# A change to a kernel

A Trainium2 kernel in raw Bass. Each change is traced through the code before it is run; then its result is given, and at the end why.

## The inputs

From the reference program:

~~~python
D_MODEL = 1024
BATCH = 1
SEQ = 256
DEPTH = 2
EPS = 1e-6
GRID_W = 64
D_MIX = D_MODEL
HEAD_DIM = 64
ATT_HEADS = (D_MIX // 2) // HEAD_DIM
ATT_KV_HEADS = 2
ATT_GROUP = ATT_HEADS // ATT_KV_HEADS
ATT_WIDTH = ATT_HEADS * HEAD_DIM
KV_WIDTH = ATT_KV_HEADS * HEAD_DIM
ATT_SCALE = HEAD_DIM ** -0.5
Q_BLOCK = 128
ROPE_THETA = 10000.0
ROPE_AXIS_DIM = HEAD_DIM // 2
HGRN_WIDTH = D_MIX // 4
HGRN_DK = 64
HGRN_DV = 64
HGRN_HEADS = HGRN_WIDTH // HGRN_DV
HGRN_CHUNK = 16
CONV_WIDTH = D_MIX - ATT_WIDTH - HGRN_WIDTH
CONV_KERNEL = 31
CONV_PAD = (CONV_KERNEL - 1) // 2
D_FF = 4 * D_MODEL
IN_COLS = ATT_WIDTH + 2 * KV_WIDTH + 5 * HGRN_WIDTH + 2 * CONV_WIDTH
N_A_LAYERS = DEPTH // 2
N_B_LAYERS = DEPTH - N_A_LAYERS
DN_ALPHA = (2.0 * DEPTH) ** 0.25
DN_BETA = (8.0 * DEPTH) ** -0.25
LN_EPS = 1e-5
HEAD_NORM_EPS = 1e-6
MIX_WIDTH = D_MODEL
MEM_LEN = 256
MEM_HEADS = 4
MEM_HEAD_DIM = D_MODEL // 16
MEM_WIDTH = MEM_HEADS * MEM_HEAD_DIM
GLA_HEADS = 4
GLA_GATE_RANK = 16
def setup_inputs(seed=0):
    out = dict(first_inputs(seed))
    for name, value in second_inputs(seed + 1).items():
        if name != "x":
            out[name + "_2"] = value
    return out
def setup_inputs(seed=0):
    import zlib
    import numpy as np
    out = dict(_drawn_inputs(seed))
    spreads = {}
    factors = {'q_norm': 5.952,
     'k_norm': 6.797,
     'conv_ln_b': 4.442,
     'a_b_gate_2': 8.0,
     'a_norm_g_2': 21.918}
    for name, (base, spread) in spreads.items():
        noise = np.random.default_rng([zlib.crc32(name.encode()), seed]).standard_normal(out[name].shape)
        drawn = base * np.exp(spread * noise) if base else spread * noise
        out[name] = jnp.asarray(drawn.astype(out[name].dtype))
    for name, factor in factors.items():
        out[name] = (out[name] * factor).astype(out[name].dtype)
    return out
~~~

## The kernel

This version passes the check below. Parts that the changes do not touch are left out, as marked.

~~~python
from contextlib import ExitStack
import numpy as np
import concourse.bass as bass
from concourse import mybir
F32 = mybir.dt.float32
BF16 = mybir.dt.bfloat16
F32R = mybir.dt.float32r
I32 = mybir.dt.int32
U32 = mybir.dt.uint32
ALU = mybir.AluOpType
ACT = mybir.ActivationFunctionType
AX = mybir.AxisListType
P = 128
TOK = 256
TT = TOK // P
D = 1024
KT = D // P
# ... lines 18 to 29 left out
MEM_H = 4
SLOT_H = 6
GROUPS = 3
# ... lines 33 to 39 left out
PAIRS = KEYS // 2
# ... lines 41 to 48 left out
N_MIX2, N_WQ, N_DENSE, N_SHARED = [11, 10], 8, 2 * PAIRS, 6
N_SECOND = [m + N_OUT + N_WQ + N_DENSE for m in N_MIX2]
HP_FIRST = [N_MEM + l * N_FIRST for l in range(DEPTH)]
HP_SHARED = N_MEM + DEPTH * N_FIRST + N_SECOND[0]
HP_SECOND = [N_MEM + DEPTH * N_FIRST, HP_SHARED + N_SHARED]
HP_DENSE = [HP_SECOND[l] + N_MIX2[l] + N_OUT + N_WQ for l in range(DEPTH)]
# ... lines 55 to 77 left out
    def mark(self, ins, s=None, n=1):
# ... lines 79 to 82 left out
    def step(self, ins, s=None):
        s = self.own if s is None else s
        self.eng.wait_ge(s, self.mark(ins, s))
def build(nc, stream, x_in, mem_in, const_in, par_in, lb_in, par2_in, wg2_in, mask_in, rows_in, sk_in, out):
    ctx = ExitStack()
    with ctx:
        sems = {}
        def sem(name):
            if name not in sems:
                sems[name] = ctx.enter_context(nc.semaphore(name))
            return sems[name]
# ... lines 94 to 110 left out
        X = at("x", [P, TT, D])
# ... lines 112 to 140 left out
        XS = at("xs", [P, TT, D], off=r1)
# ... lines 142 to 150 left out
        XS2 = at("xs2", [P, TT, D], off=mix0 + 65536 + 6144)
# ... lines 152 to 163 left out
        ROWS = at("rows", [P, 2, D])
# ... lines 165 to 193 left out
        QD = at("qd", [P, GROUPS * SLOT_H, TOK])
        KD = at("kd", [P, SLOT_H, TOK])
        VD = at("vd", [P, TT, 768])
        DM = at("dm", [P, TT, GROUPS * TOK])
        S3 = at("s3", [P, 2, GROUPS * TOK])
# ... lines 199 to 245 left out
        x_scr = nc.dram_tensor("x_scratch", [P, TT, D], F32).ap()
        PS = [ctx.enter_context(nc.psum_tensor(f"lin{i}", [P, 512], F32)) for i in range(4)]
        M = [ctx.enter_context(nc.psum_tensor(f"m{i}", [P, 512], F32)) for i in range(4)]
        UB = [PS[0:4], [M[1], M[2], M[3], PS[0]]]
# ... lines 250 to 261 left out
        def evicted(eng, i, it=0):
            eng.wait_ge(bank_free[i % 4], reads_before(i) + 1 + it)
# ... lines 264 to 282 left out
        def attention_act(act, a, g0, heads, scale, dst, part, PM=PM, PT=PT, between=lambda n: None, panel=lambda n: None):
# ... lines 284 to 291 left out
            for n in range(heads):
# ... lines 293 to 297 left out
                for qt in range(2):
                    ins = act.activation(PM[:, g % 2, qt, :], M[g % 2][:, 256 * qt:256 * qt + 256], ACT.Exp,
                                         scale=scale, bias=SMALL[:, c + 2 + qt:c + 3 + qt], accum_out=SMALL[:, c + 4 + qt:c + 5 + qt])
# ... lines 301 to 309 left out
        def _(act):
# ... lines 311 to 317 left out
            def hi_to(n):
                while nxt[0] < min(n, N_HP):
                    hi(nxt[0])
                    nxt[0] += 1
# ... lines 322 to 336 left out
            def rms_rows(junk):
                for tt in range(TT):
                    a.step(act.activation(junk[:, tt, :], X[:, tt, :], ACT.Square, accum_out=SMALL[:, tt:tt + 1]))
                rstd(SMALL[:, 2:4], SMALL[:, 0:2], D, EPS, sem("row_rstd"))
# ... lines 341 to 346 left out
            hi_to(2)
# ... lines 348 to 350 left out
            for l in range(DEPTH):
                hi_to(2 * l + 4)
                if l > 0:
                    act.wait_ge(sem("kvm_stored"), 16 * l)
                for i in (2 * l, 2 * l + 1):
                    act.wait_ge(hp_used, i + 1)
                    act.activation(KVM[:, 512 * (i % 2):512 * (i % 2) + 512], PS[i % 4][:], ACT.Copy).then_inc(bank_free[i % 4], 1)
                evicted(act, 2 * l)
                evicted(act, 2 * l + 1)
                act.dma_start(mem_scr[l], KVM[:]).then_inc(sem("kvm_stored"), 16)
            act.wait_ge(sem("x_loaded"), 16)
            for l in range(DEPTH):
                h0 = HP_FIRST[l]
                if l > 0:
                    for u in range(4):
                        evicted(act, h0 - 4 + u)
                rms_rows(XS)
                hi_to(h0 + 3)
# ... lines 369 to 373 left out
                for u in range(N_IN):
                    hi_to(h0 + u + 4)
                    i = h0 + u
                    act.wait_ge(hp_used, i + 1)
                    b = PS[i % 4]
# ... lines 379 to 390 left out
                    if u in (2, 3, 6):
                        evicted(act, i)
# ... lines 393 to 396 left out
                hi_to(h0 + N_IN + N_OUT)
# ... lines 398 to 410 left out
                rstd(XX[:, 1, 0:256], PS[1][:, 256:512], 256, EPS, sem("crs_ready"))
                act.wait_ge(sem("hss_done"), l + 1)
                rstd(TB[:], PS[2][:], HEAD, EPS)
# ... lines 414 to 427 left out
                hi_to(h1 + 2)
                for u in range(4):
                    evicted(act, h1 - 4 + u)
                rms_rows(XS2)
                hi_to(h1 + 3)
                xh_evict(2 + 2 * l, lambda k: par(l, "norm_mlp", k))
                with act.Fori(0, N_UP // 4) as it:
                    for u in range(4):
# ... lines 436 to 438 left out
                        act.activation(RB[:, u % 2, :], PS[(h1 + u) % 4][:], ACT.Relu).then_inc(bank_free[(h1 + u) % 4], 1)
                        evicted(act, h1 + u, it)
# ... lines 441 to 443 left out
                hi_to(h1 + N_UP + N_DOWN + 2)
            for l in range(DEPTH):
                s0 = HP_SECOND[l]
                act.wait_ge(sem("x_ready"), 2 * l + 1)
                act.wait_ge(hp_used, HP_SHARED if l > 0 else s0)
                for dst_, src_ in [(ROWS[:], rows_in[2 * l].partition_broadcast(P)), (KVL[:], mem_scr[l])] + \
                        ([(WG2[96:112, :], wg2_in), (P2[:], par2_in)] if l == 0 else [(DM[:], mask_in)]):
                    act.dma_start(dst_, src_).then_inc(sem(f"mix_loaded{l}"), 16)
                hi_to(HP_SHARED + 2 if l > 0 else s0 + 3)
                xh_evict(5 + 2 * l)
                if l > 0:
                    for u in range(N_SHARED):
                        hi_to(HP_SHARED + u + 4)
                        i = HP_SHARED + u
                        act.wait_ge(hp_used, i + 1)
                        b = PS[i % 4]
# ... lines 460 to 464 left out
                def mixing_panel(u):
                    hi_to(s0 + u + 4)
                    i = s0 + u
                    act.wait_ge(hp_used, i + 1)
                    b = PS[i % 4]
                    if l == 0 and u >= 5:
                        t, j = (GV, u - 5) if u < 8 else (GR, u - 8)
                        ins = act.activation(t[:, :, 256 * j:256 * j + 256], b[:].rearrange("p (t n) -> p t n", t=2), ACT.Copy)
                    else:
                        t = (QM if u == 4 else GQ[:, 2 * u:2 * u + 2, :] if u < 2 else GK[:, 2 * u - 4:2 * u - 2, :]) if l == 0 \
                            else QM if u == 0 else QD[:, 2 * u - 2:2 * u, :]
                        ins = act.activation(flat(t[:] if t is QM else t), b[:], ACT.Copy)
                    ins.then_inc(bank_free[i % 4], 1)
                k96 = slice(0, GLA_K)
                if l == 0:
                    for u in range(4):
                        mixing_panel(u)
                    act.wait_ge(sem("gpre_read"), 1)
                    act.wait_ge(sem("mix_loaded0"), 64)
                    for h in range(4):
                        ins = act.activation(EXA[k96, h, :], M[h // 2][k96, 256 * (h % 2):256 * (h % 2) + 256], ACT.Abs, bias=P2[k96, h:h + 1])
                    a.step(ins)
                    a.step(act.activation(flat(EXB[k96]), flat(EXA[k96]), ACT.Exp, scale=-1.0))
                    a.step(act.activation(flat(EXA[k96]), flat(EXB[k96]), ACT.Ln, bias=1.0), sem("lsig_ready"))
                    mixing_panel(4)
                    act.wait_ge(sem("cum_ready"), 1)
                    a.mark(act.activation(flat(EXA[k96]), flat(B[k96]), ACT.Exp, scale=1.0 / 16))
                    a.mark(act.activation(flat(EXB[k96]), flat(B[k96]), ACT.Exp, scale=-1.0 / 16))
                    a.mark(act.activation(flat(KE[k96]), flat(KE[k96]), ACT.Exp, scale=1.0 / 16))
                    a.step(act.activation(BL[k96], B[k96].rearrange("p h (n c) -> p (h n) c", c=GLA_C)[:, :, GLA_C - 1], ACT.Exp, scale=1.0 / 16), sem("gexp_ready"))
                    mixing_panel(5)
                else:
                    mixing_panel(0)
                p0 = 6 if l == 0 else 1
# ... lines 499 to 511 stand in the diff
                    a.step(ins, sem("ker_ready"))
                    a.step(act.activation(flat(RG[:]), flat(GR[:]), ACT.Exp, scale=-1.0))
                    sigmoid(flat(RG[:]), sem("rsig_ready"))
                    for ch in range(4):
                        rows = slice(64 * (ch % 2), 64 * (ch % 2) + 64)
                        act.wait_ge(sem("oc_done"), ch + 1)
                        for j in range(2):
                            ins = act.activation(GO[rows, ch // 2, 384 * j:384 * j + 384], M[2 + j][rows, 0:384], ACT.Copy)
                        a.step(ins, sem("go_ready"))
                    act.wait_ge(sem("gss_ready"), 1)
                    rstd(SMALL[:, 48:56], SMALL[:, 48:56], GLA_V, EPS, sem("grs_ready"))
                    act.wait_ge(sem("got_done"), 1)
                    for kt in range(6):
                        ins = act.activation(XH[:, kt, :], M[kt // 2][:, 256 * (kt % 2):256 * (kt % 2) + 256], ACT.Copy, scale=P2[:, 4 + kt:5 + kt])
                        if kt % 2 == 1:
                            a.mark(ins, sem("mix_high0"))
                else:
# ... lines 529 to 534 stand in the diff
                        act.wait_ge(sem("dnb_ready"), n + 1)
                        c = 48 + 2 * (n % 2)
                        a.mark(act.activation(S3[:, n % 2, :], S3[:, n % 2, :], ACT.Exp, scale=KEYS ** -0.5, bias=SMALL[:, c:c + 1],
                                              accum_out=SMALL[:, c + 1:c + 2]), sem("dexp_ready"))
                        if n >= 3 and n % 2 == 1:
# ... lines 540 to 548 stand in the diff
                rstd(SMALL[:, 60:62], SMALL[:, 56:60].rearrange("p (t k) -> p t k", k=2)[:, :, 1], 1, LN_EPS, sem("ln_rstd"))
                def head_scores(h):
                    act.wait_ge(sem("keysc_done"), PH * l + h + 1)
                    a.mark(act.activation(SC[:, :, 2 * h:2 * h + 2, :], M[h % 4][:].rearrange("p (t s k) -> p t s k", t=TT, s=2), ACT.Copy), sem("keysc_ready"))
                act.wait_ge(sem("x_ready"), 2 * l + 2)
                act.dma_start(x_scr, X[:]).then_inc(sem("x_spilled"), 16)
                act.dma_start(SK[:], sk_in[l]).then_inc(sem("keys_loaded"), 16)
                hi_to(w0 + 3)
                xh_evict(6 + 2 * l)
                for u in range(N_WQ):
                    hi_to(w0 + u + 4)
                    i = w0 + u
                    act.wait_ge(hp_used, i + 1)
                    act.activation(flat(QP[:, 2 * u:2 * u + 2, :]), PS[i % 4][:], ACT.Copy).then_inc(bank_free[i % 4], 1)
                    if u >= 1:
                        head_scores(u - 1)
                head_scores(PH - 1)
                d0 = w0 + N_WQ
                for s in range(AHEAD):
                    hi_to(d0 + s + 4)
                    act.wait_ge(hp_used, d0 + s + 1)
                    act.activation(HA[:, s, :], PS[s % 2][:], ACT.Copy).then_inc(sem("ahead_copied"), 1)
# ... lines 571 to 583 left out
                def table_copy(q, k, it=0, per=2):
                    n = t0 + STEPS * q + k
                    act.wait_ge(sem("table_done"), n + 1 + it * per)
                    act.activation(G[q % 2][:, :, bass.ds(it * (per * TPS) + TPS * k, TPS)].rearrange("p b t -> p t b"),
                                   PS[2 + k % 2][:].rearrange("p (t b) -> p t b", b=BC), ACT.Copy).then_inc(sem("table_ready"), 1)
                def gelu(s, it=0):
                    act.wait_ge(hp_used, d0 + u_at(s) + 1 + it * 4)
                    act.wait_ge(sem("al_ready"), s00 + s - 1 + it * 2)
                    act.activation(GE[:, s % 2, :], PS[s % 2][:], ACT.Gelu).then_inc(sem("ge_ready"), 1)
# ... lines 593 to 637 left out
                hi_to(d0 + N_DENSE + 2)
                act.wait_ge(sem("ln_var"), 2 * l + 2)
                rstd(SMALL[:, 60:62], SMALL[:, 56:60].rearrange("p (t k) -> p t k", k=2)[:, :, 1], 1, LN_EPS, sem("ln_rstd"))
        def attention_dve(dve, v, g0, heads, scale, PM=PM, between=lambda n: None):
# ... lines 642 to 647 left out
            def head_scale(n):
# ... lines 649 to 652 left out
                for qt in range(2):
                    ins = dve.tensor_scalar(PM[:, g % 2, qt, :], PM[:, g % 2, qt, :], SMALL[:, c + 6 + qt:c + 7 + qt], None, ALU.mult)
# ... lines 655 to 662 left out
        def _(dve):
# ... lines 664 to 668 left out
            def lo_to(n):
                while nxt[0] < min(n, N_HP):
                    lo(nxt[0])
                    nxt[0] += 1
# ... lines 673 to 688 left out
            def residual(h):
                for u in range(4):
                    i = h + u
                    if u >= 2:
                        lo_to(h + 4 + u - 1)
                    dve.wait_ge(hp_used, i + 1)
                    xv = X[:, :, 256 * u:256 * u + 256]
                    dve.tensor_tensor(xv, xv, PS[i % 4][:].rearrange("p (t n) -> p t n", t=2), ALU.add).then_inc(bank_free[i % 4], 1)
                for u in range(4):
                    evicted(dve, h + u)
# ... lines 699 to 703 left out
            v.step(dve.tensor_tensor(LBS[:, 8:12], LBS[:, 0:4], LBS[:, 4:8], ALU.add))
# ... lines 705 to 707 left out
            v.step(dve.tensor_tensor(LBS[:, 4:8], LBS[:, 4:8], LBS[:, 0:4], ALU.add))
            lb4 = [LB[:, l, :, :, 0].rearrange("p a b -> p a b") for l in range(DEPTH)]
            p4 = [LBS[:, 4 * l:4 * l + 4].rearrange("p (a b) -> p a b", b=2) for l in range(DEPTH)]
            for l in range(DEPTH):
                v.step(dve.tensor_tensor(lb4[l], p4[l], p4[0], ALU.subtract))
                v.step(dve.tensor_scalar(LB[:, l, :, :, 1], lb4[l], -1.0, 1.0, ALU.mult, ALU.add))
            dve.memset(UP[:], 0.0).then_inc(sem("hid_ready"), 2)
            lo_to(2)
            xl_evict(0)
            lo_to(4)
            for l in range(DEPTH):
                h0 = HP_FIRST[l]
                if l == 0:
                    lo_to(h0 + 2)
                norm_rows(XS, 2 * l + 1)
                xl_evict(1 + 2 * l, lambda k: par(l, "norm_mix", k))
                lo_to(h0 + 7)
                dve.wait_ge(sem("gates_ready"), 3 * l + 2)
                for d in range(2):
                    for ht in range(2):
                        c = slice(256 * ht, 256 * ht + 256)
                        lb, om = LB[:, l, d, ht, 0:1], LB[:, l, d, ht, 1:2]
                        v.mark(dve.tensor_scalar(F[:, d, c], E[:, d, c], om, lb, ALU.mult, ALU.add))
                        v.step(dve.tensor_scalar(KG[:, d, c], E[:, d, c], -1.0, 1.0, ALU.mult, ALU.add))
                        v.step(dve.tensor_scalar(KG[:, d, c], KG[:, d, c], om, None, ALU.mult))
                lo_to(h0 + 9)
                evicted(dve, h0 + 1)
                dve.wait_ge(sem("vt_ready"), l + 1)
                v.step(dve.memset(ACC[:], 0.0))
                def conv_gate():
                    evicted(dve, h0 + 5)
# ... lines 739 to 748 left out
                def lag_sum(value):
                    count, here = value
                    dve.wait_ge(sem("dve_step"), count)
                    return v.mark(dve.tensor_tensor(v16(ACC[:])[:, :, here], v16(ACC[:])[:, :, here], v16(TB[:])[:, :, here], ALU.add))
                for n in range(2 * CHUNK):
# ... lines 754 to 757 left out
                    lo_to(h0 + (9 if n < 2 else 10 if n < 9 else N_IN + N_OUT))
# ... lines 759 to 781 left out
                for ct in range(2):
                    c = slice(256 * ct, 256 * ct + 256)
                    v.step(dve.tensor_scalar(AC[:, c], M[2][:, c], par(l, "cb", ct), None, ALU.add), sem("cy0_ready"))
                keys_end, decays = [XX[:, 0, :], TB[:]], [SCN, W]
                for d in range(2):
# ... lines 787 to 797 left out
                    v.step(dve.tensor_tensor_scan(o, back[0], back[1], 0.0, ALU.mult, ALU.add))
# ... lines 799 to 805 left out
                for d in range(2):
# ... lines 807 to 809 left out
                    for n, tt in enumerate((0, 1) if d == 0 else (1, 0)):
                        dve.wait_ge(sem("u_done"), 8 * l + 4 * d + 2 * n + 2)
                        for c in range(8) if d == 0 else range(7, -1, -1):
                            ch = 8 * tt + c
                            to = ch + 1 if d == 0 else ch - 1
                            if 0 <= to < NCH:
                                for ht in range(2):
                                    dve.wait_ge(sem("dve_step"), last[ht])
                                    last[ht] = v.mark(dve.scalar_tensor_tensor(
                                        out=ST[d][:, ht, to, :], in0=ST[d][:, ht, ch, :], scalar=dec[:, ht, ch:ch + 1],
                                        in1=UB[d][2 * n + ht][:, 64 * c:64 * c + 64], op0=ALU.mult, op1=ALU.add))
                    dve.wait_ge(sem("dve_step"), last[1])
                    v.step(dve.memset(SMALL[:, 41:42], 0.0), sem("state_ready"))
                for i in (7, 8, 9):
                    evicted(dve, h0 + i)
                v.step(dve.tensor_tensor(flat(QK2[:]), flat(QK[:]), flat(QK[:]), ALU.mult), sem("qsq_ready"))
                dve.wait_ge(sem("csum_done"), l + 1)
                for ct in range(2):
                    c = slice(256 * ct, 256 * ct + 256)
                    v.step(dve.scalar_tensor_tensor(out=W[:, c], in0=PS[1][:, 0:256], scalar=-1.0 / 256, in1=AC[:, c], op0=ALU.mult, op1=ALU.add))
# ... lines 830 to 837 left out
                v.step(dve.tensor_tensor(ACC[:], ACC[:], M[0][:], ALU.add))
# ... lines 839 to 844 left out
                v.step(dve.tensor_tensor(flat(QK[:]), flat(QK[:]), flat(QK3[:]), ALU.add), sem("qk_ready"))
                def mix_low(a, b, n):
                    dve.wait_ge(sem("mixh_ready"), n)
                    v.step(dve.tensor_tensor(flat(XL[:, a:b, :]), flat(MIXF[:, a:b, :]), flat(XH[:, a:b, :].bitcast(F32)), ALU.subtract), sem("mixl_ready"))
                def other_outputs(n):
# ... lines 850 to 857 left out
                    elif n == 2:
                        dve.wait_ge(sem("crs_ready"), l + 1)
                        for ct in range(2):
# ... lines 861 to 863 left out
                            ins = dve.tensor_scalar(AC[:, c], W[:, c], par(l, "lnb", ct), None, ALU.add)
# ... lines 865 to 871 left out
                    elif n == 7:
                        mix_low(4, 8, 2 * l + 1)
                lo_to(h0 + N_IN + N_OUT)
                attention_dve(dve, v, 8 * l, 8, HEAD ** -0.5, between=other_outputs)
                mix_low(0, 4, 2 * l + 2)
# ... lines 877 to 880 left out
                lo_to(h1 + 3)
# ... lines 882 to 893 left out
                lo_to(h1 + N_UP + N_DOWN + 2)
                residual(h1 + N_UP + N_DOWN - 4)
            STATS = SMALL[:, 64:112].rearrange("p (t c k) -> p t c k", t=TT, k=6)
            def layer_norm(n, chunks):
# ... lines 898 to 905 left out
                for tt in range(TT):
                    ins = dve.scalar_tensor_tensor(out=X[:, tt, :], in0=X[:, tt, :], scalar=SMALL[:, 60 + tt:61 + tt], in1=ROWS[:, 1, :],
                                                   op0=ALU.mult, op1=ALU.add)
# ... lines 909 to 925 left out
            for l in range(DEPTH):
                s0 = HP_SECOND[l]
                xl_evict(5 + 2 * l)
                lo_to(HP_SHARED + 2 if l > 0 else s0 + 3)
                if l == 0:
                    lo_to(s0 + 7)
                    dve.wait_ge(sem("mix_loaded0"), 64)
                    dve.wait_ge(sem("gpre_done"), 1)
                    for h in range(4):
                        ins = dve.tensor_scalar(LG[k96, h, :], M[h // 2][k96, 256 * (h % 2):256 * (h % 2) + 256], P2[k96, h:h + 1], 0.0, ALU.add, ALU.min)
                    v.step(ins, sem("gpre_read"))
                    v.step(dve.tensor_copy(flat(SM[:]).rearrange("p (n c) -> p n c", c=GLA_C), cst("gscan").unsqueeze(1).to_broadcast([P, 16, GLA_C])))
                    dve.wait_ge(sem("lsig_ready"), 1)
                    v.step(dve.tensor_tensor(flat(LG[k96]), flat(LG[k96]), flat(EXA[k96]), ALU.subtract))
                    v.step(dve.tensor_tensor_scan(flat(B[k96]), flat(SM[k96]), flat(LG[k96]), 0.0, ALU.mult, ALU.add))
                    bc = B[k96].rearrange("p h (n c) -> p (h n) c", c=GLA_C)
                    v.step(dve.tensor_tensor(KE[k96].rearrange("p h (n c) -> p (h n) c", c=GLA_C),
                                             bc[:, :, GLA_C - 1].unsqueeze(2).to_broadcast([GLA_K, 16, GLA_C]), bc, ALU.subtract), sem("cum_ready"))
                    lo_to(s0 + 8)
                    dve.wait_ge(sem("gexp_ready"), 1)
                    v.mark(dve.tensor_tensor(flat(KE[k96]), flat(KE[k96]), flat(GK[k96]), ALU.mult))
                    v.mark(dve.tensor_tensor(flat(KTD[k96]), flat(EXB[k96]), flat(GK[k96]), ALU.mult))
                    v.step(dve.scalar_tensor_tensor(out=flat(QTD[k96]), in0=flat(GQ[k96]), scalar=GLA_K ** -0.5, in1=flat(EXA[k96]),
                                                    op0=ALU.mult, op1=ALU.mult), sem("gqk_ready"))
# ... lines 950 to 961 stand in the diff
                                                    op0=ALU.mult, op1=ALU.min))
                    v.step(dve.scalar_tensor_tensor(out=ATT[:], in0=cm, scalar=-3.0e38, in1=ATT[:], op0=ALU.mult, op1=ALU.max), sem("gattm_ready"))
                    for ch in range(3):
                        dve.wait_ge(sem("uc_done"), ch + 1)
                        for h in range(4):
                            u_ = M[h // 2][k96, GLA_V * (h % 2):GLA_V * (h % 2) + GLA_V]
                            if ch == 0:
                                ins = dve.tensor_copy(STA[k96, h, :], u_)
                            else:
                                ins = dve.scalar_tensor_tensor(out=STA[k96, h, :], in0=STA[k96, h, :], scalar=BL[k96, 4 * h + ch:4 * h + ch + 1],
                                                               in1=u_, op0=ALU.mult, op1=ALU.add)
                        v.step(ins, sem("sta_ready"))
                    dve.wait_ge(sem("rsig_ready"), 1)
                    v.step(dve.tensor_tensor(flat(RG[:]), flat(RG[:]), flat(GR[:]), ALU.mult))
                    dve.wait_ge(sem("go_ready"), 4)
                    v.step(dve.tensor_tensor(flat(GO2[:]), flat(GO[:]), flat(GO[:]), ALU.mult))
                    v.step(dve.tensor_reduce(SMALL[:, 48:56], GO2[:].rearrange("p t (h c) -> p (t h) c", h=4), AX.X, ALU.add), sem("gss_ready"))
                    dve.wait_ge(sem("grs_ready"), 1)
                    v.step(dve.tensor_tensor(flat(GO[:]), flat(GO[:]), flat(RG[:]), ALU.mult))
                    go = GO[:].rearrange("p t (h c) -> p (t h) c", h=4)
                    v.step(dve.tensor_tensor(go, go, SMALL[:, 48:56].unsqueeze(2).to_broadcast([P, 8, GLA_V]), ALU.mult), sem("gon_ready"))
                else:
# ... lines 984 to 994 stand in the diff
                    def slot_sum(n):
                        dve.wait_ge(sem("dexp_ready"), n + 1)
                        if n >= 4 and n % 2 == 0:
                            dve.wait_ge(sem("dpt_done"), n // 2 - 1)
                        c = 49 + 2 * (n % 2)
                        o = PD[:, (n // 2) % 2, n % 2, :]
                        v.mark(dve.reciprocal(SMALL[:, 53:54], SMALL[:, c:c + 1]))
# ... lines 1002 to 1009 stand in the diff
                lo_to(s0 + N_MIX2[l] + 3)
                if l == 0:
                    for kt in range(6):
                        if kt % 2 == 0:
                            dve.wait_ge(sem("mix_high0"), kt // 2 + 2)
                        v.mark(dve.scalar_tensor_tensor(out=XL[:, kt, :], in0=M[kt // 2][:, 256 * (kt % 2):256 * (kt % 2) + 256], scalar=P2[:, 4 + kt:5 + kt],
# ... lines 1016 to 1022 stand in the diff
                lo_to(w0)
                for u in range(4):
                    i = s0 + N_MIX2[l] + u
                    if u >= 2:
                        lo_to(w0 + u - 1)
                    dve.wait_ge(hp_used, i + 1)
                    xv = X[:, :, 256 * u:256 * u + 256]
                    dve.scalar_tensor_tensor(out=xv, in0=xv, scalar=DN_ALPHA, in1=PS[i % 4][:].rearrange("p (t n) -> p t n", t=2),
                                             op0=ALU.mult, op1=ALU.add).then_inc(bank_free[i % 4], 1)
                    evicted(dve, i)
                    for tt in range(TT):
                        ins = dve.bn_stats(STATS[:, tt, u, :], X[:, tt, 256 * u:256 * u + 256])
                v.step(ins)
                layer_norm(2 * l + 1, 4)
                xl_evict(6 + 2 * l)
                lo_to(w0 + 3)
                d0 = w0 + N_WQ
                if l == 0:
                    v.step(dve.tensor_copy(IOT[:], cst("iota").unsqueeze(2).to_broadcast([P, KEYS, TPS])))
                for h in range(PH):
                    lo_to(min(w0 + h + 6, d0))
# ... lines 1044 to 1048 left out
                for tt in range(TT):
                    two = TS[:, tt].rearrange("p (h s) k -> p h s k", s=2)
                    for a0, a1, b1, c0 in ((0, FULL, TOPK, 0), (FULL, TOPK, NARROW, FULL * TOPK)):
                        shape = [P, PH, a1 - a0, b1]
                        ins = dve.tensor_tensor(CD[:, tt, :, c0:c0 + (a1 - a0) * b1].rearrange("p h (i j) -> p h i j", j=b1),
                                                two[:, :, 0, a0:a1].unsqueeze(3).to_broadcast(shape),
                                                two[:, :, 1, 0:b1].unsqueeze(2).to_broadcast(shape), ALU.add)
# ... lines 1056 to 1069 left out
                v.step(dve.tensor_tensor(JF[:].rearrange("p s g k -> p s (g k)"), BF[:, 0:2, :], BF[:, 2:4, :], ALU.add))
                for side in range(2):
# ... lines 1072 to 1075 left out
                    for n in (8, 4, 2):
                        v.step(dve.tensor_tensor(EQ[:, :, 0:n, :], EQ[:, :, 0:n, :], EQ[:, :, n:2 * n, :], ALU.add))
                    v.step(dve.tensor_tensor(SEL[:, side].rearrange("p t (h k) -> p (t h) k", k=TOPK), EQ[:, :, 0, :], EQ[:, :, 1, :], ALU.add))
                dve.wait_ge(sem("gx_ready"), l + 1)
                v.step(dve.tensor_reduce(GSUM[:], GX[:], AX.X, ALU.add))
# ... lines 1081 to 1090 left out
                lo_to(d0 + AHEAD + 3)
# ... lines 1092 to 1149 left out
                lo_to(d0 + N_DENSE + 2)
                dve.wait_ge(sem("f_done"), l + 1)
                dve.wait_ge(sem("x_back"), 32 * (l + 1))
                for tt in range(TT):
                    for n in range(2):
                        xv = X[:, tt, 512 * n:512 * n + 512]
                        ins = dve.scalar_tensor_tensor(out=xv, in0=xv, scalar=DN_ALPHA, in1=M[2 * tt + n][:], op0=ALU.mult, op1=ALU.add)
# ... lines 1157 to 1165 left out
        def _(pool):
            p = Steps(pool, sem("pool_step"))
            pool.wait_ge(sem("cst_loaded"), 48)
            for l in range(DEPTH):
                h0 = HP_FIRST[l]
                evicted(pool, h0)
# ... lines 1172 to 1184 left out
        def _(pe):
# ... lines 1186 to 1201 left out
            def half(i, modes, it=0, hh=XH, hl=XL, k0=0, first=True, last=True, between=lambda c: None, inst=None):
# ... lines 1203 to 1206 left out
                s, b = i % SLOTS, PS[i % 4]
# ... lines 1208 to 1230 left out
            def attention_pe(g0, heads, q, k, val, part, PM=PM, PT=PT, panel=lambda n: None):
                def scores(n):
# ... lines 1233 to 1235 left out
                    for qt in range(2):
                        ins = pe.matmul(M[g % 2][:, 256 * qt:256 * qt + 256], q(n)[:, P * qt:P * qt + P], k(n), start=True, stop=True)
# ... lines 1238 to 1241 left out
                for n in range(heads):
# ... lines 1243 to 1246 left out
                    for kt in range(2):
                        for qt in range(2):
                            ins = pe.transpose(M[2][:, 256 * kt + P * qt:256 * kt + P * qt + P], PM[:, g % 2, qt, P * kt:P * kt + P], cst("ident"))
# ... lines 1250 to 1264 left out
            for l in range(DEPTH):
# ... lines 1266 to 1280 left out
                evicted(pe, h0)
# ... lines 1282 to 1305 left out
                for u in range(N_IN - 4, N_IN):
                    evicted(pe, h0 + u)
# ... lines 1308 to 1315 left out
                def from_states(d):
                    pe.wait_ge(sem("state_ready"), 2 * l + d + 1)
                    for ht in range(2):
                        for ch in range(NCH):
                            for j in range(2):
# ... lines 1321 to 1324 left out
                                started.add(j)
                    ins.then_inc(sem("inter_done"), 1)
                def over_channels(ready, src, c0, done):
                    pe.wait_ge(sem(ready), 2 * (l + 1))
                    for ct in range(2):
                        ins = pe.matmul(PS[1][:, c0:c0 + 256], cst("ones"), src[:, 256 * ct:256 * ct + 256], start=(ct == 0), stop=(ct == 1))
# ... lines 1331 to 1351 left out
                pe.matmul(PS[2][:], cst("blk"), XX[:, 0, :], start=True, stop=True).then_inc(sem("hss_done"), 1)
# ... lines 1353 to 1369 left out
            for l in range(DEPTH):
                s0 = HP_SECOND[l]
# ... lines 1372 to 1374 left out
                        half(HP_SHARED + u, "cc" if u < 3 else "rr", inst=7 if u == 0 else None)
                def mixing_panel(u):
                    half(s0 + u, "rr" if l == 0 and u >= 5 else "cc", inst=5 if l == 0 and u == 0 else None)
                if l == 0:
                    for u in range(4):
                        mixing_panel(u)
                    evicted(pe, s0)
                    pe.wait_ge(sem("mix_loaded0"), 64)
                    for h in range(4):
                        ins = pe.matmul(M[h // 2][k96, 256 * (h % 2):256 * (h % 2) + 256], WG2[96:112, GLA_K * h:GLA_K * h + GLA_K],
                                        GQ[96:112, 0, :], start=True, stop=True, tile_position=(96, 0))
                    ins.then_inc(sem("gpre_done"), 1)
                    mixing_panel(4)
                    mixing_panel(5)
                    pe.wait_ge(sem("lsig_ready"), 1)
                else:
                    mixing_panel(0)
                    pe.wait_ge(sem("mix_loaded1"), 48)
                evicted(pe, s0 + (4 if l == 0 else 0))
                p0 = 6 if l == 0 else 1
                attention_pe(16 + 4 * l, MEM_H, lambda n: QM[64 * (n % 2):64 * (n % 2) + 64, n // 2, :],
# ... lines 1396 to 1407 stand in the diff
                            ins = pe.transpose(M[2 + tt][:, GLA_K * h:GLA_K * h + GLA_K], KE[k96, h, P * tt:P * tt + P], cst("ident")[k96, k96])
                    ins.then_inc(sem("ket_done"), 1)
                    for h in range(4):
                        for ch in range(4):
                            c = slice(GLA_C * ch, GLA_C * ch + GLA_C)
                            a_ = GLA_C * (2 * h + ch // 2)
                            ins = pe.matmul(M[0][64 * (ch % 2):64 * (ch % 2) + 64, a_:a_ + GLA_C], KTD[k96, h, c], QTD[k96, h, c], start=True, stop=True)
                    ins.then_inc(sem("gatt_done"), 1)
                    pe.wait_ge(sem("gattm_ready"), 1)
                    pe.wait_ge(sem("ker_ready"), 1)
                    for ch in range(4):
                        r, tt = slice(64 * (ch % 2), 64 * (ch % 2) + 64), ch // 2
                        if ch >= 1:
                            pe.wait_ge(sem("sta_ready"), ch)
                            pe.wait_ge(sem("go_ready"), ch)
                        for h in range(4):
                            o = M[2 + h // 2][r, GLA_V * (h % 2):GLA_V * (h % 2) + GLA_V]
                            ins = pe.matmul(o, ATT[r, 2 * h + tt, :], GV[r, tt, GLA_V * h:GLA_V * h + GLA_V], start=True, stop=(ch == 0))
                            if ch > 0:
                                ins = pe.matmul(o, QTD[k96, h, GLA_C * ch:GLA_C * ch + GLA_C], STA[k96, h, :], start=False, stop=True)
                        ins.then_inc(sem("oc_done"), 1)
                        if ch < 3:
                            for h in range(4):
                                ins = pe.matmul(M[h // 2][k96, GLA_V * (h % 2):GLA_V * (h % 2) + GLA_V], KER[r, tt, GLA_K * h:GLA_K * h + GLA_K],
                                                GV[r, tt, GLA_V * h:GLA_V * h + GLA_V], start=True, stop=True)
                            ins.then_inc(sem("uc_done"), 1)
                    pe.wait_ge(sem("gon_ready"), 1)
                    for kt in range(6):
                        for tt in range(TT):
                            c = 256 * (kt % 2) + P * tt
                            ins = pe.transpose(M[kt // 2][:, c:c + P], GO[:, tt, P * kt:P * kt + P], cst("ident"))
# ... lines 1439 to 1450 stand in the diff
                    slot_scores(1)
                    for sl in range(SLOT_H):
                        if sl + 1 < SLOT_H:
                            slot_scores(2 * sl + 2)
                            slot_scores(2 * sl + 3)
                        pe.wait_ge(sem("dsm_ready"), 2 * sl + 2)
                        if sl >= 1:
                            pe.wait_ge(sem("dpt_ready"), sl)
                        for kt in range(2):
# ... lines 1460 to 1465 stand in the diff
                        for kt in range(2):
                            ins = pe.matmul(M[3][:, 0:256], VD[:, kt, P * sl:P * sl + P], PTD[:, kt, :], start=(kt == 0), stop=(kt == 1))
                        ins.then_inc(sem("dpv_done"), 1)
                    pe.wait_ge(sem("do_ready"), SLOT_H)
                    pe.wait_ge(sem("dsc_read"), 2 * SLOT_H)
                pe.wait_ge(sem("mix2l_ready"), l + 1)
                for u in range(N_OUT):
                    half(s0 + N_MIX2[l] + u, "rr")
                w0 = s0 + N_MIX2[l] + N_OUT
                transposes(6 + 2 * l, X, lambda: pe.wait_ge(sem("x_ready"), 2 * l + 2))
                def head_scores(h):
                    evicted(pe, w0 + h)
                    if h >= 4:
                        pe.wait_ge(sem("keysc_ready"), PH * l + h - 3)
                    for tt in range(TT):
                        for side in range(2):
                            c = 256 * tt + P * side
                            ins = pe.matmul(M[h % 4][:, c:c + P], QP[:, 2 * h + side, P * tt:P * tt + P], SK[:, side, :], start=True, stop=True)
                    ins.then_inc(sem("keysc_done"), 1)
                pe.wait_ge(sem("keys_loaded"), 16 * (l + 1))
                for u in range(N_WQ):
# ... lines 1487 to 1492 left out
                def expert_in(s, it=0):
# ... lines 1494 to 1500 left out
                    for c in range(2):
                        n = slice(P * c, P * c + P)
                        for k in range(KT):
                            ins = three(PS[s % 2][:, 256 * c:256 * c + 256], wh[:, k, n], wl[:, k, n], XH[:, k, :], XL[:, k, :], k == 0, k == KT - 1)
# ... lines 1505 to 1517 left out
                def table(q, k, it=0, per=2):
# ... lines 1519 to 1524 left out
                    for t in range(TPS):
                        for c in range(3):
                            ins = pe.matmul(PS[2 + k % 2][:, BC * t:BC * t + BC], oa[:, :, t], ob[:, c, :, t], start=(c == 0), stop=(c == 2))
# ... lines 1528 to 1566 left out
def _half_panels(w):
    n = w.shape[1]
    return w.reshape(KT, P, n // 256, 256).transpose(2, 1, 0, 3).reshape(n // 256, P, HP)
# ... lines 1570 to 1599 left out
def _order_in():
    sizes = [512, 128, 128, 256, 256, 256, 256, 256, 256, 256]
    at = np.concatenate([[0], np.cumsum(sizes)])
    qa, ka, va, qh, ih, ff, fb, gh, ac, gc = [np.arange(at[n], at[n + 1]) for n in range(10)]
    heads = qa.reshape(8, HEAD)
    q = np.concatenate([heads[[c, c + 4]].reshape(-1) for c in range(4)])
    return np.concatenate([ih, qh, ff, fb, gh, ac, gc, ka, va, q])
def _order_out():
    heads = np.arange(512).reshape(8, HEAD)
    return np.concatenate([heads[[c, c + 4]].reshape(-1) for c in range(4)] + [np.arange(512, 1024)])
def _columns(v):
    return v.reshape(v.shape[0], -1, P).transpose(0, 2, 1)
def layout_first(inp):
# ... lines 1613 to 1619 left out
        parts.append(_half_panels(f("w_in")[l][:, oi]))
        parts.append(_half_panels(f("w_out")[l][oo]))
        parts.append(_half_panels(f("w_mlp_in")[l]))
        for kc in range(4):
            parts.append(_half_panels(f("w_mlp_out")[l][1024 * kc:1024 * kc + 1024]))
    par = np.concatenate([
        _columns(f("norm_mix")), _columns(f("norm_mlp")),
        np.tile(f("q_norm"), (1, 2))[:, :, None], np.tile(f("k_norm"), (1, 2))[:, :, None],
        _columns(f("hgrn_norm")),
        f("conv_w").reshape(DEPTH, CONV_K, 2, P).transpose(0, 3, 2, 1).reshape(DEPTH, P, 62),
        _columns(f("conv_b")), _columns(f("conv_ln_g")), _columns(f("conv_ln_b"))], axis=2)
    lb = np.stack([f("hgrn_lb_fwd"), f("hgrn_lb_bwd")], 1).reshape(DEPTH, 2, 2, P).transpose(3, 0, 1, 2).reshape(P, 8)
    lb = np.concatenate([lb, np.zeros((P, 8), np.float32)], 1)
    return parts, par, lb
def layout_second(inp):
    f = lambda n: np.asarray(inp[n])
    parts = []
    qk = np.arange(GLA_H * GLA_K).reshape(GLA_H, GLA_K)
    wa = f("a_w_in_2")[0]
    n_qk, n_v = GLA_H * GLA_K, GLA_H * GLA_V
    gate0 = 2 * n_qk + 2 * n_v
    pad = np.zeros((D, 2 * GLA_H, P), np.float32)
# ... lines 1642 to 1648 stand in the diff
        parts.append(_half_panels(w_in))
        parts.append(_half_panels(f("w_out_2")[l]))
        parts.append(_half_panels(f("peer_w_q_2")[l]))
        u = f("peer_u_2")[l].reshape(KEYS, PAIRS, 2, KT, P).transpose(1, 4, 3, 2, 0).reshape(PAIRS, P, HP)
        v = f("peer_v_2")[l].reshape(KEYS, PAIRS, 2, D).transpose(1, 0, 2, 3).reshape(PAIRS, P, HP)
        dense = np.empty((2 * PAIRS, P, HP), np.float32)
        for s in range(PAIRS):
            dense[u_at(s)], dense[v_at(s)] = u[s], v[s]
        parts.append(dense)
    par2 = np.zeros((P, 16), np.float32)
    par2[:GLA_K, 0:GLA_H] = f("a_b_gate_2")[0].reshape(GLA_H, GLA_K).T
    par2[:, 4:10] = f("a_norm_g_2")[0].reshape(6, P).T
    rows = np.stack([np.stack([f(f"ln_{n}_g_2")[l], f(f"ln_{n}_b_2")[l]]) for l in range(DEPTH) for n in ("mix", "ffn")])
    keys = np.ascontiguousarray(f("peer_sub_keys_2").transpose(0, 3, 1, 2))
    return parts, par2, np.ascontiguousarray(f("a_w_gate2_2")[0]), rows, keys
def _dilated_mask():
    i, j = np.arange(TOK)[:, None], np.arange(TOK)[None, :]
    groups = [(i >= j) & (i - j <= w) & ((i - j) % d == 0) for w, d in ((128, 1), (512, 4), (2048, 16))]
    m = np.where(np.stack(groups, 1), 0.0, NEG).astype(np.float32)
    return np.ascontiguousarray(m.reshape(TT, P, GROUPS * TOK).transpose(1, 0, 2))
def kernel(**inputs):
    import concourse.bacc as _bacc
# ... lines 1671 to 1674 left out
    arrays = {"stream": np.concatenate(parts + more, 0), "x": f("x")[0], "mem": f("mem_2")[0], "consts": _constants(),
# ... lines 1676 to 1679 left out
    out = nc.dram_tensor("out", (TOK, D), F32, kind="ExternalOutput").ap()
# ... lines 1681 to 1683 left out
    return np.asarray(r.results[0]["out"]).reshape(1, TOK, D)
~~~

## The check

Each version is built for the chip and then run in the instruction-level simulator with its race detector on. The run must end, and the outputs must be finite and agree with the reference within bounds. A version can fail by a data race, a semaphore race, a deadlock, NaN or inf, wrong values, a read of memory that it has not written, or a refusal by the build. The simulator fills memory that was never written with NaN and refuses most reads of bytes that still belong to an earlier tile.

## Change 1, to the kernel above

~~~diff
--- before.py
+++ after.py
@@ -499,13 +499,12 @@
                 attention_act(act, a, 16 + 4 * l, MEM_H, HEAD ** -0.5, lambda n: MIX2[64 * (n % 2):64 * (n % 2) + 64, 6 + n // 2, :],
                               lambda n: 64 * (n % 2), PM2, PT2,
                               panel=lambda n: mixing_panel(p0 + n))
-                for u in range(p0 + MEM_H + 1, N_MIX2[l]):
-                    mixing_panel(u)
+                p1 = p0 + MEM_H + 1
                 def mix_high(a0, a1):
                     a.mark(act.activation(flat(XH[:, a0:a1, :]), flat(MIX2[:, a0:a1, :]), ACT.Copy), sem(f"mix_high{l}"))
-                mix_high(6, 8)
-                hi_to(s0 + N_MIX2[l] + 3)
                 if l == 0:
+                    mix_high(6, 8)
+                    hi_to(s0 + N_MIX2[l] + 3)
                     act.wait_ge(sem("ket_done"), 1)
                     for tt in range(TT):
                         ins = act.activation(KER[:, tt, :], M[2 + tt][:, 0:384], ACT.Copy)
@@ -529,6 +528,8 @@
                     def slot_out(sl):
                         act.wait_ge(sem("dpt_done"), sl + 1)
                         a.mark(act.activation(flat(PTD[:]), M[2][:], ACT.Copy), sem("dpt_ready"))
+                        if p1 + sl < N_MIX2[l]:
+                            mixing_panel(p1 + sl)
                         act.wait_ge(sem("dpv_done"), sl + 1)
                         a.mark(act.activation(MIX2[:, sl, :], M[3][:, 0:256], ACT.Copy), sem("do_ready"))
                     for n in range(2 * SLOT_H):
@@ -540,9 +541,11 @@
                             slot_out(n // 2 - 1)
                     act.wait_ge(sem("do_ready"), SLOT_H - 1)
                     mix_high(0, SLOT_H - 1)
+                    mix_high(6, 8)
                     slot_out(SLOT_H - 1)
                     act.wait_ge(sem("do_ready"), SLOT_H)
                     mix_high(SLOT_H - 1, SLOT_H)
+                    hi_to(s0 + N_MIX2[l] + 3)
                 w0 = s0 + N_MIX2[l] + N_OUT
                 hi_to(w0 + 3)
                 act.wait_ge(sem("ln_var"), 2 * l + 1)
@@ -950,12 +953,12 @@
                 p0 = s0 + (6 if l == 0 else 1)
                 lo_to(p0 + 3)
                 attention_dve(dve, v, 16 + 4 * l, MEM_H, HEAD ** -0.5, PM2, between=lambda n: lo_to(p0 + 4 + n))
-                lo_to(s0 + N_MIX2[l])
                 def mix_low(a, b, n):
                     dve.wait_ge(sem(f"mix_high{l}"), n)
                     v.mark(dve.tensor_tensor(flat(XL[:, a:b, :]), flat(MIX2[:, a:b, :]), flat(XH[:, a:b, :].bitcast(F32)), ALU.subtract))
-                mix_low(6, 8, 1)
                 if l == 0:
+                    lo_to(s0 + N_MIX2[l])
+                    mix_low(6, 8, 1)
                     dve.wait_ge(sem("gatt_done"), 1)
                     cm = cst("causal").unsqueeze(1).to_broadcast([P, 8, GLA_C])
                     v.step(dve.scalar_tensor_tensor(out=ATT[:], in0=cm, scalar=3.0e38, in1=M[0][:].rearrange("p (a c) -> p a c", c=GLA_C),
@@ -984,11 +987,10 @@
                     dve.wait_ge(sem("mix_loaded1"), 48)
                     def slot_max(n):
                         dve.wait_ge(sem("dsc_done"), n + 1)
-                        b2 = [M[0], M[1]] if n % 2 == 0 else [PS[0], PS[1]]
                         c = 48 + 2 * (n % 2)
                         for g in range(2):
                             w = slice(0, 512) if g == 0 else slice(512, 768)
-                            ins = dve.tensor_tensor(S3[:, n % 2, w], b2[g][:, 0:w.stop - w.start], DM[:, n % 2, w], ALU.add)
+                            ins = dve.tensor_tensor(S3[:, n % 2, w], M[g][:, 0:w.stop - w.start], DM[:, n % 2, w], ALU.add)
                         v.step(ins, sem("dsc_read"))
                         v.step(dve.tensor_reduce(SMALL[:, 52:53], S3[:, n % 2, :], AX.X, ALU.max))
                         v.step(dve.tensor_scalar(SMALL[:, c:c + 1], SMALL[:, 52:53], -KEYS ** -0.5, None, ALU.mult), sem("dnb_ready"))
@@ -1002,8 +1004,11 @@
                         v.step(dve.tensor_tensor(S3[:, n % 2, 0:256], S3[:, n % 2, 0:256], S3[:, n % 2, 256:512], ALU.add))
                         v.step(dve.tensor_tensor(S3[:, n % 2, 0:256], S3[:, n % 2, 0:256], S3[:, n % 2, 512:768], ALU.add))
                         v.step(dve.tensor_scalar(o, S3[:, n % 2, 0:256], SMALL[:, 53:54], None, ALU.mult), sem("dsm_ready"))
+                    lo_to(s0 + 9)
                     slot_max(0)
                     for n in range(2 * SLOT_H):
+                        if n == 4:
+                            lo_to(s0 + N_MIX2[l])
                         if n + 1 < 2 * SLOT_H:
                             slot_max(n + 1)
                         slot_sum(n)
@@ -1016,7 +1021,8 @@
                                                         in1=XH[:, kt, :].bitcast(F32), op0=ALU.mult, op1=ALU.subtract))
                 else:
                     mix_low(0, SLOT_H - 1, 2)
-                    mix_low(SLOT_H - 1, SLOT_H, 3)
+                    mix_low(6, 8, 3)
+                    mix_low(SLOT_H - 1, SLOT_H, 4)
                 dve.wait_ge(sem("dve_step"), v.count["dve_step"])
                 v.step(dve.memset(SMALL[:, 46:47], 0.0), sem("mix2l_ready"))
                 w0 = s0 + N_MIX2[l] + N_OUT
@@ -1396,12 +1402,11 @@
                              lambda n: KVL[64 * (n % 2):64 * (n % 2) + 64, 256 * (n // 2):256 * (n // 2) + 256],
                              lambda n, kt: KVL[:, 512 + 256 * kt + 64 * n:512 + 256 * kt + 64 * n + 64], lambda n: 64 * (n % 2), PM2, PT2,
                              panel=lambda n: mixing_panel(p0 + n))
-                for u in range(p0 + MEM_H + 1, N_MIX2[l]):
-                    mixing_panel(u)
-                for u in range(4):
-                    evicted(pe, s0 + N_MIX2[l] - 4 + u)
+                p1 = p0 + MEM_H + 1
                 pe.wait_ge(sem("o_ready"), 16 + MEM_H * (l + 1))
                 if l == 0:
+                    for u in range(4):
+                        evicted(pe, s0 + N_MIX2[l] - 4 + u)
                     pe.wait_ge(sem("gqk_ready"), 1)
                     for tt in range(TT):
                         for h in range(4):
@@ -1439,12 +1444,12 @@
                     ins.then_inc(sem("got_done"), 1)
                 else:
                     def slot_scores(n):
-                        if n >= 2:
-                            pe.wait_ge(sem("dsc_read"), n - 1)
+                        if n >= 1:
+                            pe.wait_ge(sem("dsc_read"), n)
                         sl, qt = divmod(n, 2)
-                        b2 = [M[0], M[1]] if n % 2 == 0 else [PS[0], PS[1]]
+                        evicted(pe, s0 + 1 + (GROUPS * sl + GROUPS - 1) // 2)
                         for g in range(GROUPS):
-                            ins = pe.matmul(b2[g // 2][:, 256 * (g % 2):256 * (g % 2) + 256], QD[:, SLOT_H * g + sl, P * qt:P * qt + P],
+                            ins = pe.matmul(M[g // 2][:, 256 * (g % 2):256 * (g % 2) + 256], QD[:, GROUPS * sl + g, P * qt:P * qt + P],
                                             KD[:, sl, :], start=True, stop=True)
                         ins.then_inc(sem("dsc_done"), 1)
                     slot_scores(0)
@@ -1460,6 +1465,8 @@
                             for qt in range(2):
                                 ins = pe.transpose(M[2][:, 256 * kt + P * qt:256 * kt + P * qt + P], PD[:, sl % 2, qt, P * kt:P * kt + P], cst("ident"))
                         ins.then_inc(sem("dpt_done"), 1)
+                        if p1 + sl < N_MIX2[l]:
+                            mixing_panel(p1 + sl)
                         pe.wait_ge(sem("dpt_ready"), sl + 1)
                         if sl >= 1:
                             pe.wait_ge(sem("do_ready"), sl)
@@ -1642,7 +1649,8 @@
     pad[:, :, :GLA_K] = wa[:, :2 * n_qk].reshape(D, 2 * GLA_H, GLA_K)
     pad[:, 0, GLA_K:GLA_K + 16] = wa[:, gate0:gate0 + 16]
     a_in = np.concatenate([pad.reshape(D, -1), wa[:, gate0 + 16:], wa[:, 2 * n_qk:gate0]], axis=1)
-    b_in = np.roll(f("b_w_in_2")[0], 256, axis=1)
+    wb, n_q = f("b_w_in_2")[0], GROUPS * SLOT_H * P
+    b_in = np.concatenate([wb[:, n_q:], wb[:, :n_q].reshape(D, GROUPS, SLOT_H, P).transpose(0, 2, 1, 3).reshape(D, n_q)], axis=1)
     for l, w_in in enumerate([a_in, b_in]):
         if l > 0:
             parts.append(_half_panels(f("shared_w_kv_2")))
~~~

### Trace

1. The hunks in order.
 - ACT, after the memory attention: the loop over the remaining panels goes and `p1 = p0 + MEM_H + 1` is kept. `mix_high(6, 8)` and `hi_to(s0 + N_MIX2[l] + 3)` move under `l == 0`.
 - ACT `slot_out`: `mixing_panel(p1 + sl)` is added after the PTD copy (PS banks, QD, bank_free, hp_used).
 - ACT tail of l = 1: `mix_high(6, 8)` goes between `mix_high(0, 5)` and `slot_out(5)`, and `hi_to` goes at the end (XH, mix_high1).
 - DVE head: `lo_to(s0 + N_MIX2[l])` and `mix_low(6, 8, 1)` become l = 0 only.
 - DVE `slot_max`: it always reads M[0] and M[1].
 - DVE loop: `lo_to(s0 + 9)` before it, and `lo_to(s0 + N_MIX2[l])` at n == 4.
 - DVE tail: `mix_low(6, 8, 3)` and `mix_low(SLOT_H - 1, SLOT_H, 4)`.
 - PE: the panel loop is removed, and the four `evicted` waits become l = 0 only.
 - PE `slot_scores`: waits `dsc_read >= n`, waits for a QD panel, uses M only, and takes QD index `GROUPS * sl + g`.
 - PE slot loop: `mixing_panel(p1 + sl)` after the transposes.
 - Host: the columns of b_in are reordered.

2. Panel numbers. For l = 0, p0 = 6 and p1 = 11 = N_MIX2[0], so the removed loops were empty there. For l = 1, p0 = 1, p1 = 6 and N_MIX2[1] = 10. Panels 6, 7, 8 and 9 now run in slots 0 to 3 on both PE and ACT. Slots 4 and 5 give 10 and 11 and are skipped on both engines.

3. Weight order. Panel u ≥ 1 writes `QD[:, 2 * u - 2:2 * u, :]`. The new host order puts column block 3·sl + g for (slot, group), after the last 256 columns: n_q = 3·6·128 = 2304, and `wb[:, n_q:]` is the same block that `np.roll(..., 256)` moved to the front. `QD[:, GROUPS * sl + g]` reads it back with g inside sl. The order matches.

4. Is QD written before its read? The wait names panel 1 + (3·sl + 2)//2: for sl = 0 to 5 that is 2, 3, 5, 6, 8, 9. Slot 1 reads QD 3, 4, 5, where 4 and 5 come from panel 3 and 3 from panel 2. ACT copies panels in order, and the Trainium skill's PSUM page gives ScalarE a strict FIFO. PE issues scores for sl + 1 at the top of trip sl. At trip 2 it needs panel 6, issued in trip 0. At trip 3 it needs panel 8, issued in trip 2. At trip 4 it needs panel 9, issued in trip 3. Each is issued earlier on PE, and ACT evicts it in `slot_out(sl)`. Covered.

5. M[0] and M[1] are now single-buffered. Scores(n) waits `dsc_read >= n`. The n-th increment comes from `slot_max(n - 1)` after its last add of M. Scores(1) waits 1, scores(3) waits 3, scores(11) waits 11. DVE reads after `dsc_done >= n + 1`. For the first write, the attention readers of M are behind `o_ready`. No write meets a reader in the same bank.

6. Can the tighter wait lock the loop? Scores(3) needs slot_max(2), which follows slot_sum(0), which needs dexp_ready 1. ACT gives that after dnb_ready 1. Scores(5) needs slot_max(4), in DVE's n = 3 trip, which needs scores(4). `slot_sum(3)` needs dexp 4, already reachable. ACT calls `slot_out(0)` after exp(3), and PE's transposes for slot 0 need dsm_ready 2. The chain advances. At the last trip (sl = 5) no new scores are issued.

7. Do the panel conversions lock it? The bodies of `hi`, `lo` and the head of `half` are left out, so only order is compared. `lo_to(s0 + 9)` handles index s0 + 8, and ACT's panel 5 in the attention runs `hi_to(s0 + 9)`, so its high part comes first. At n == 4, `lo_to(s0 + 10)` handles s0 + 9, whose high part comes from panel 6 in `slot_out(0)`, after exp(3). DVE has already finished slot_max(3) and slot_sum(1), so ACT can get there. PE runs panel 6 before it waits for dpt_ready 1, and panel 6's low part is already done. Panel 9 runs in trip 3, after that low part. The later `hi_to(s0 + 13)` ran without low parts above s0 + 9 in the old order too. No cycle shows.

8. Late panels read XH and XL. Can `mix_high` overwrite XH under them? ACT's `mixing_panel(9)` waits `hp_used >= s0 + 10` inside `slot_out(3)`. `mix_high(0, 5)` and `mix_high(6, 8)` come after the whole n loop, so PE has finished reading. DVE writes XL only after a mix_high count. That hazard is closed by the move itself.

9. PS banks after the removed waits. Scores no longer use PS[0] or PS[1]. The output panels s0 + 10 and on reuse the banks of 6 to 9, and `mix2l_ready` comes only after the high copies, which ACT issues after evicting those panels. That is enough order.

10. Count mix_high1 against its new waits. The increments for l = 1 all come through `a.mark(..., sem(f"mix_high{l}"))` in `mix_high`. The printed ACT branch has three calls:
 - `mix_high(0, SLOT_H - 1)` → 1
 - `mix_high(6, 8)` → 2
 - `mix_high(SLOT_H - 1, SLOT_H)` → 3

 The earlier `mix_high(6, 8)` now stands under `if l == 0:`, so it gives nothing for l = 1.

11. The DVE waits are 2, 3 and 4. `mix_low(0, 5, 2)` is met at 2. `mix_low(6, 8, 3)` is met at 3, one later than needed. `mix_low(SLOT_H - 1, SLOT_H, 4)` runs `dve.wait_ge(sem("mix_high1"), 4)`. Does a mark add more than one? The signature has n = 1, though its body is left out. In the old code three calls met waits 1, 2, 3. In layer 0, one `mix_high` plus three marks meet waits `kt // 2 + 2` = 2, 3, 4. So each mark adds one and the total is 3.

12. Could a later ACT instruction supply the fourth? After `mix_high(5, 6)` ACT reaches `act.wait_ge(sem("ln_var"), 2 * l + 1)`. By its name and place this belongs to the `layer_norm` that DVE runs after the output residual, past `mix_low`. PE's output panels wait for `mix2l_ready` = 2, which DVE also signals only after `mix_low`. The residual in turn waits for hp_used of those panels. DVE waits for a count nobody can give, and PE and ACT wait for DVE.

13. Weighing. Steps 3 to 9 find the scores, QD timing, bank reuse and conversions in order. The wait for 4 against a total of 3 is certain on every schedule and comes after the slot loop of layer 1. The forecast is a stop with DVE at mix_high1, PE at mix2l_ready and ACT at ln_var.

Verdict before the run: it deadlocks (chance of passing: 4 in 100).

### Result

The version deadlocked.

~~~text
DeadlockException: Deadlock detected!
simulate(): machine quiescent with 8 timeline(s) still parked — deadlock:
  The program has branches, so an instruction said to be still to come may never run.
  Core 0: DVE is stuck at I-6251 (TensorTensor, kernel.py:958): mix_high1 (Sem190) is 3 and must be >= 4. Everything found on this core that adds to it has run; ACT I-2283 (Activation, kernel.py:504) is the last in program order.
  Core 0: ACT is stuck at I-2289 (Activation, kernel.py:317): hp_used (Sem110) is 263 and must be >= 264. PE I-18216 (Matmult, kernel.py:1203) would add 1, but comes 48 instructions after I-18168, where PE is stuck; 59 more instructions would add to it.
  Core 0: SP is stuck at I-22463 (FusedRegOps, just before kernel.py:276): lo_ready (Sem109) is 266 and must be >= 267. PL I-7440 (TensorTensor, kernel.py:1189) would add 1, but comes 1 instruction after I-7439, where PL is stuck; 56 more instructions would add to it.
  Core 0: PE is stuck at I-18168 (EventSemaphore, just before kernel.py:1201): mix2l_ready (Sem220) is 1 and must be >= 2. DVE I-6253 (Memset, kernel.py:1027) would add 1, but comes 1 instruction after I-6251, where DVE is stuck.
  Core 0: PL is stuck at I-7439 (EventSemaphore, just before kernel.py:1189): lo_ready (Sem109) is 266 and must be >= 275. DVE I-6256 (TensorTensor, kernel.py:671) would add 1, but comes 3 instructions after I-6251, where DVE is stuck; 56 more instructions would add to it.
~~~

## Trying a fix

Steps 10 and 11 found it: DVE needs `mix_high1` 4, and all three additions have run. PE at `mix2l_ready` follows; ACT stops at `hp_used` 264, not at `ln_var`. The repair renumbers the three waits to the ACT order: 1, 2, 3.

~~~diff
--- before.py
+++ after.py
@@ -1021,7 +1021,7 @@
                                                         in1=XH[:, kt, :].bitcast(F32), op0=ALU.mult, op1=ALU.subtract))
                 else:
-                    mix_low(0, SLOT_H - 1, 2)
-                    mix_low(6, 8, 3)
-                    mix_low(SLOT_H - 1, SLOT_H, 4)
+                    mix_low(0, SLOT_H - 1, 1)
+                    mix_low(6, 8, 2)
+                    mix_low(SLOT_H - 1, SLOT_H, 3)
                 dve.wait_ge(sem("dve_step"), v.count["dve_step"])
                 v.step(dve.memset(SMALL[:, 46:47], 0.0), sem("mix2l_ready"))
~~~

Each wait now names the count given by the `mix_high` that wrote its own slice of XH, so DVE can signal `mix2l_ready` 2 and release PE and ACT. XL is still written only after ACT has waited for panel 9's `hp_used`. The remaining risk is a race or wrong value from the moved panels that the stop concealed; the column order and bank waits appear sound, so passing is likely. Chance of passing: 90 in 100.

The patched version passed the check.

The run confirms that the three renumbered waits clear the deadlock and that no second fault showed in the simulator; the patched version was not run on a chip. The patch cures the fault. It adds no order beyond what each slice needs: each wait names the call that wrote its slice. Nothing the change set out to do is given up: panels 6 to 9 stay in the slot loop.

## Why change 1 failed

The rule comes from the code's count and the message: a wait for at least a count ends only if the increments already made and those that can still come add up to at least that count. Before the change, `mix_high(6, 8)` ran first in both layers, so the layer 1 waits 1, 2 and 3 each matched the call that wrote their slice. The move changed that order but not the total of 3, while the change raised the last wait to 4.

A chip would meet the same unending wait: the Trainium skill's page "Debugging Trainium Hangs" names unsatisfiable semaphore waits as a cause of kernel hangs. The failing version was not run on a chip.

The trace in hindsight. The forecast of a deadlock was right, and steps 10 and 11 decided it. Step 11 inferred what the left-out body of `mark` adds from waits that the passing code meets. A wait that is met shows only that the marks add enough; the message settles that they add no more, since `mix_high1` is 3 after the last addition.

Step 12 is false in "ACT reaches `act.wait_ge(sem("ln_var"), 2 * l + 1)`", and step 13 repeats it with "ACT at ln_var". ACT stops earlier, at line 317: the `hi_to` calls stand between the last `mix_high` and the `ln_var` wait. Step 12's link from `ln_var` to `layer_norm` rested on left-out lines.

Doubts about the conversions, QD timing and reused banks in steps 4 to 9 are settled for the checker, since the patched version, with only the waits changed, passes.

To carry over. When a change moves or reorders the calls that raise a counted semaphore, count the increments per layer and branch again, and match each wait to the call that writes the data it guards. A wait above the total that all engines can add to its semaphore on the path taken never ends.
